# A change to a kernel

A Trainium2 kernel in raw Bass. Each change is traced through the code before it is run; then its result is given, and at the end why.

## The inputs

From the reference program:

~~~python
D_MODEL = 1024
BATCH = 1
SEQ = 1024
DEPTH = 1
D_MIX = D_MODEL
RET_WIDTH = D_MIX // 2
RET_HEADS = 4
RET_HEAD_DIM = RET_WIDTH // RET_HEADS
RET_CHUNK = 128
ROPE_BASE = 10000.0
SSM_WIDTH = D_MIX - RET_WIDTH
SSM_GROUP = 16
SSM_GROUPS = SSM_WIDTH // SSM_GROUP
SSM_STATE = 64
DT_MIN = 1e-3
DT_MAX = 1e-1
D_FF = 4 * D_MODEL
NORM_EPS = 1e-6
IN_COLS = 4 * RET_WIDTH + SSM_WIDTH
_first_inputs = first_inputs
CTX_LEN = 256
GRID_W = 64
D_SSM = D_MODEL
SSM_HEADDIM = 64
SSM_HEADS = D_SSM // SSM_HEADDIM
SSM_GROUPS_2 = 2
D_STATE = 128
D_CONV = 5
CHUNK = 128
D_POOL = D_MODEL
POOL_WINDOWS = (2, 4, 8, 16)
POOL_GROUP = D_POOL // len(POOL_WINDOWS)
D_MIX_2 = D_SSM + D_POOL
D_XBC = D_SSM + 2 * SSM_GROUPS_2 * D_STATE
D_IN_PROJ = D_SSM + D_XBC + 2 * SSM_HEADS + D_POOL
D_FF_2 = 4 * D_MODEL
EPS = 1e-6
IN_SPLITS = (D_SSM, D_SSM + D_XBC, D_SSM + D_XBC + 2 * SSM_HEADS)
_first_inputs_2 = second_inputs
_narrow_inputs = second_inputs
_drawn_inputs = setup_inputs
def setup_inputs(seed=0):
    out = dict(first_inputs(seed))
    for name, value in second_inputs(seed + 1).items():
        if name != "x":
            out[name + "_2"] = value
    return out
def setup_inputs(seed=0):
    import zlib
    import numpy as np
    out = dict(_drawn_inputs(seed))
    spreads = {}
    factors = {}
    for name, (base, spread) in spreads.items():
        noise = np.random.default_rng([zlib.crc32(name.encode()), seed]).standard_normal(out[name].shape)
        drawn = base * np.exp(spread * noise) if base else spread * noise
        out[name] = __import__('jax').numpy.asarray(drawn.astype(out[name].dtype))
    for name, factor in factors.items():
        out[name] = (out[name] * factor).astype(out[name].dtype)
    return out
~~~

## The kernel

This version passes the check below. Parts that the changes do not touch are left out, as marked.

~~~python
import math
from contextlib import ExitStack
import numpy as np
import concourse.bass as bass
from concourse import mybir
# ... lines 6 to 11 stand in the diff
SEQ = 1024
KT = D_MODEL // P
NC = SEQ // P
HALF = 512
LINE = 64
# ... lines 17 to 22 left out
GROUP_CH = 16
STEP = P // GROUP_CH
# ... lines 25 to 27 left out
GT = GPT // 2
D_FF = 4096
HID = 4
# ... lines 31 to 33 left out
CTX = 256
CC = CTX // P
TOK2 = CTX + SEQ
SSM_HEADS = 16
HDIM = 64
NGRP = 2
HPG = SSM_HEADS // NGRP
XBC_TILES = 12
TAPS = 5
GRID_W = 64
ROWS = SEQ // GRID_W
WINDOWS = (2, 4, 8, 16)
EDGE = max(WINDOWS) // 2
# ... lines 47 to 71 left out
IDENT, CENTER, TRI_LE, TRI_GE, TRI_GT, TRI_LT = range(6)
# ... lines 73 to 76 left out
MLP_TILES = (MLP_STEPS + 2) * STEP_TILES
ADA_TILES = 48
XBC_END = P1_TILES + P2_TILES + MLP_TILES + XBC_TILES
# ... lines 80 to 85 left out
    def link(self, ins):
        self.n += 1
        ins.then_inc(self.sem, 1)
        self.eng.wait_ge(self.sem, self.base + self.n)
# ... lines 90 to 98 left out
def bc(ap, dim, n):
    ap = ap.unsqueeze(dim)
    shape = list(ap.shape)
    shape[dim] = n
    return ap.broadcast_to(shape)
class Kit:
    pass
def placed(nc, ctx, k, names=""):
    at = [k.low_at]
    def sb(name, shape, dt=F32, high=False):
        size = -(-4 * math.prod(shape[1:]) // LINE) * LINE
        if high or at[0] + size > k.low_at + LOW_BYTES:
            sb.at = nc.sbuf_base
            return ctx.enter_context(nc.sbuf_tensor(name + names, shape, dt))
        sb.at, at[0] = at[0], at[0] + size
        return nc.alloc_sbuf_tensor_at(name + names, shape, dt, offset=sb.at)
    return sb
def open_kit(nc, ctx, d):
    k = Kit()
    def sb(name, shape, dt=F32):
        return ctx.enter_context(nc.sbuf_tensor(name, shape, dt))
    def sem(name):
        return ctx.enter_context(nc.semaphore(name))
    k.wstream = d.wstream
    k.ps = ctx.enter_context(nc.psum_tensor("ps", [P, 8, HALF], F32))
    k.w_raw = sb("w_raw", [P, 2, KT * P])
    k.mats = sb("mats", [P, 6, P])
    k.vecs = sb("vecs", [P, VEC_COLS])
    k.zeros = sb("zeros", [P, 1])
    k.mean_col, k.head_col, k.eps = sb("mean_col", [P, 1]), sb("head_col", [P, 1]), sb("eps", [P, 1])
    k.fold_col = sb("fold_col", [P, 1])
    k.c_silu = sb("c_silu", [P, KT, 2])
    k.ada_w = sb("ada_w", [P, KT * P])
# ... lines 132 to 142 left out
    k.pair_free = [sem("pair_free0"), sem("pair_free1")]
# ... lines 144 to 172 left out
        ins = pe.matmul(o, w_lo, a_hi[:, c], start=False, stop=last)
    return ins
def tile_products(pe, k, s, hi, lo, outs, kts=KT, at=0, kt0=0, opens=True, closes=True):
    for kt in range(kts):
        c = slice(at + kt * P, at + (kt + 1) * P)
        ins = products(pe, k.w_hi[:, s, c], k.w_lo[:, s, c], hi[:, kt0 + kt, :], lo[:, kt0 + kt, :], outs,
                       opens and kt == 0, closes and kt == kts - 1)
# ... lines 180 to 182 left out
def gemm(pe, k, n, s, uses, hi, lo, outs=None):
    pe.wait_ge(k.w_split, n + 1)
    pe.wait_ge(k.pair_free[s], uses)
    tile_products(pe, k, s, hi, lo, outs or both_halves(k, s)).then_inc(k.tile_done, 1)
def phase1(nc, k, d):
    with ExitStack() as ctx:
        sb = placed(nc, ctx, k)
        def sem(name):
            return ctx.enter_context(nc.semaphore(name))
# ... lines 192 to 204 left out
        hs = sb("hs", [P, 2, GT, STEP, GROUP_CH])
# ... lines 206 to 238 left out
        X = [k.ps[:, 4:6, :], k.ps[:, 6:8, :]]
        Xf = [x.rearrange("p a b -> p (a b)") for x in X]
        pair = [k.ps[:, 2 * s:2 * s + 2, :].rearrange("p a b -> p (a b)") for s in range(2)]
# ... lines 242 to 248 left out
        def _(sp):
# ... lines 250 to 259 left out
            sp.dma_start(k.mats[:, :, :], d.mats.rearrange("m p c -> p m c")).then_inc(const_in, 16)
# ... lines 261 to 464 left out
        def _(act):
            def step_sizes(i):
                act.wait_ge(prm_in, 16 * (i + 1))
                act.activation(sm[:, 0, :], prm[:, PRM["ldt"][0]:PRM["ldt"][1]], ACT.Exp).then_inc(dt_ready, 1)
            def parameters_act(i):
                act.wait_ge(mag_ready, i + 1)
                act.activation(sm[:, 3, :], sm[:, 2, :], ACT.Exp).then_inc(exps_ready, 1)
                act.activation(sm[:, 4, :], sm[:, 2, :], ACT.Exp, scale=float(STEP)).then_inc(exps_ready, 1)
# ... lines 473 to 489 left out
            act.activation(yc[:, :], Xf[0], ACT.Copy).then_inc(x_parts, 1)
# ... lines 491 to 605 left out
        def _(dve):
            ch = Chain(dve, dve_chain)
            tt, ts, stt = dve.tensor_tensor, dve.tensor_scalar, dve.scalar_tensor_tensor
# ... lines 609 to 801 left out
            def weights(i):
# ... lines 803 to 882 left out
def signals(nc, ctx, stage, names):
    return {n: ctx.enter_context(nc.semaphore(f"{stage}_{n}")) for n in names.split()}
# ... lines 885 to 892 left out
    def __init__(self, nc, ctx, name, k, w, gain, following=None, loads=False):
# ... lines 894 to 971 left out
        w, cols = self.w, half_of(h)
# ... lines 973 to 979 left out
        w, cols = self.w, slice(h * HC, (h + 1) * HC)
# ... lines 981 to 985 left out
        k, w, cols = self.k, self.w, half_of(h)
# ... lines 987 to 998 left out
        w, bias, cols = self.w, self.following[1], half_of(h)
# ... lines 1000 to 1007 left out
        k, w, cols = self.k, self.w, half_of(h)
# ... lines 1009 to 1049 left out
        ins = tile_products(pe, k, q, hi, lo, [(k.ps[:, 2 * q + h, :], half_of(h))], kts=KT // 2, at=part * (KT // 2) * P,
                            kt0=kt0, opens=part == 0, closes=part == 1)
# ... lines 1052 to 1134 left out
def phase2(nc, ctx, k, d, w, turn):
# ... lines 1136 to 1139 left out
    X, Xf = aux(k)
    pair = [k.ps[:, 2 * q:2 * q + 2, :].rearrange("p a b -> p (a b)") for q in range(2)]
# ... lines 1142 to 1182 left out
    def scalar(act):
        def high(t):
            act.activation(w.a_hi[:, t, :], ret[t][:, :], ACT.Copy).then_inc(s["mhi"], 1)
# ... lines 1186 to 1190 left out
        def out(i):
            q = i % 2
            act.wait_ge(k.pair_free[q], base // 2 + i // 2 + 1)
            act.activation(w.g_hi[:, i, :], w.mix[:, q, :], ACT.Copy).then_inc(s["yhi"], 1)
# ... lines 1195 to 1201 left out
        act.activation(yc[:, :], Xf[1], ACT.Copy).then_inc(s["centred"], 1)
# ... lines 1203 to 1212 left out
        def take(m, h):
            n, q = out0 + h * KT + m, m % 2
            act.wait_ge(k.tile_done, n + 1)
            act.activation(w.mix[:, m, half_of(h)], k.ps[:, 2 * q + h, :], ACT.Copy).then_inc(k.pair_free[q], 1)
# ... lines 1217 to 1219 left out
    def vector(dve):
        tt = dve.tensor_tensor
# ... lines 1222 to 1224 left out
        def glu(i):
# ... lines 1226 to 1230 left out
            tt(w.mix[:, q, :], pair[q], w.acc[:, :], ALU.mult).then_inc(k.pair_free[q], 1)
# ... lines 1232 to 1259 left out
        ch.link(dve.scalar_tensor_tensor(out=k.mod[:, m, :], in0=k.md[:, first:first + KT, who], scalar=1.0,
                                         in1=k.vecs[:, slice(*VEC[norm])], op0=ALU.add, op1=ALU.mult))
# ... lines 1262 to 1265 left out
def mlp_phase(nc, ctx, k, d, w, base, name, before, turn, ada=False, out=None, ahead=False):
# ... lines 1267 to 1269 left out
    if ada:
        ada_rows = w.place("ada_rows", [P, 3, P])
        ada_sum = w.place("ada_sum", [P, HID, 3, P])
        ada_w = [k.ada_w, w.place("ada_w", [P, KT * P])]
    xs = [ctx.enter_context(nc.semaphore(f"{name}_aux_free{q}")) for q in range(2)]
    rows_done, ada_done = (ctx.enter_context(nc.semaphore(f"{name}_{n}")) for n in ("ada_rows_done", "ada_done"))
    X, Xf = aux(k)
    pair = [k.ps[:, 2 * q:2 * q + 2, :].rearrange("p a b -> p (a b)") for q in range(2)]
# ... lines 1278 to 1309 left out
    def tensor(pe):
# ... lines 1311 to 1336 left out
        def half_step(first, h, other):
            n0, g0 = tile_base(first, h), hidden_uses(first, h)
            cols = half_of(h)
            for t in range(HID):
                n, q = n0 + t, t % 2
                outs = [(k.ps[:, 2 * q + h, :], cols)]
# ... lines 1343 to 1406 left out
    def scalar(act):
# ... lines 1408 to 1410 left out
        def rows_summed(i):
            act.wait_ge(rows_done, i)
            act.activation(ada_rows[:, :, :].rearrange("p m c -> p (m c)"), X[0][:, 0, 0:3 * P], ACT.Copy,
                           scale=float(D_MODEL)).then_inc(xs[0], 1)
# ... lines 1415 to 1427 left out
        def half_step(first, h, other, own):
# ... lines 1429 to 1438 left out
            def high(t):
                act.wait_ge(s["square"], g0 + t + 1)
                act.activation(w.g_hi[:, t, cols], w.tmp[:, t % 2, cols], ACT.Copy).then_inc(s["hhi"], 1)
# ... lines 1442 to 1492 left out
        def step(i, sums):
            n = BODY + i * per
            for t in range(HID):
                act.wait_ge(k.tile_done, n + t + 1)
                act.wait_ge(s["hlo"], i * HID + (2 * HID + max(t - 1, 0)))
                act.activation(w.tmp[:, t % 2, :], pair[t % 2], ACT.Relu).then_inc(k.pair_free[t % 2], 1)
                if sums:
                    modulations_summed(i, t)
                act.wait_ge(s["square"], i * HID + (2 * HID + t + 1))
                act.activation(w.g_hi[:, t, :], w.tmp[:, t % 2, :], ACT.Copy).then_inc(s["hhi"], 1)
# ... lines 1503 to 1521 left out
    def vector(dve):
        ch = Chain(dve, s["chain"])
        tt = dve.tensor_tensor
        def half_step(first, h, other, own):
# ... lines 1526 to 1528 left out
            def square(t):
                dve.wait_ge(k.pair_free[t % 2], (n0 + t) // 2 + 1)
                tmp = w.tmp[:, t % 2, cols]
                tt(tmp, tmp, tmp, ALU.mult).then_inc(s["square"], 1)
# ... lines 1533 to 1592 left out
        def weighted(i, t, who, at, first_sum):
            done = at * KT if at < HID else HID * KT + (at - HID) * 2 * KT
            dve.wait_ge(ada_in[at % 2], i * (ROUND_TILES // 2 * 16) + (at // 2 + 1) * 16)
            for kt in range(KT):
                for c in range(who):
                    sums, weights = ada_sum[:, t, first_sum + c, :], ada_w[at % 2][:, kt * P:(kt + 1) * P]
# ... lines 1599 to 1605 left out
        def step(i, sums):
            n = BODY + i * per
            for t in range(HID):
                dve.wait_ge(k.pair_free[t % 2], BODY // 2 + i * (per // 2) + t // 2 + 1)
                tt(w.tmp[:, t % 2, :], w.tmp[:, t % 2, :], w.tmp[:, t % 2, :], ALU.mult).then_inc(s["square"], 1)
# ... lines 1611 to 1617 left out
            for t in range(HID):
# ... lines 1619 to 1622 left out
                tt(w.mix[:, 2 * t, :], w.mix[:, 2 * t, :], pair[q], ALU.add).then_inc(k.pair_free[q], 1)
# ... lines 1624 to 1638 left out
ALL_C = NC + CC
XS0 = 4
PAD = TAPS // 2
RAW_X, RAW_C = 0, SEQ + 2 * PAD
RAW_COLS = TOK2 + 4 * PAD
# ... lines 1644 to 1646 left out
SC_FORE, SC_REAR, SC_HEAD, SC_T, SC_S = 0, P, 2 * P, 2 * P + 16, 2 * P + 17
SCAN_COLS = 2 * P + 19
# ... lines 1649 to 1651 left out
    pass
def open_scan(nc, ctx, k):
    v = Scan()
    v.place = sb = placed(nc, ctx, k)
    v.a_hi, v.a_lo = k.a_hi, k.a_lo
# ... lines 1657 to 1667 stand in the diff
        def sb(n, shape, dt=F32):
            return ctx.enter_context(nc.sbuf_tensor(n, shape, dt))
        regions = [k.ps[:, 3 * q:3 * q + 3, :].rearrange("p a b -> p (a b)") for q in range(2)]
        c_hi, c_lo = sb("hc_hi", [P, KT, CTX], F32R), sb("hc_lo", [P, KT, CTX], F32R)
        raw = sb("raw4", [P, RAW_COLS])
        dt, dta = sb("dt", [P, ALL_C, 32]), sb("dta", [P, ALL_C, 32])
        sums = sb("sums4", [P, NC, 2, 2, 2, SSM_HEADS], F32R)
        cv = sb("cv4", [P, 2, CONV_COLS])
        wdt_raw = k.ada_w[:, 0:KT * 32]
        WDT = KT * 32
        wdt_hi, wdt_lo = sb("wdt_hi", [P, WDT + 96], F32R), sb("wdt_lo", [P, WDT + 96], F32R)
# ... lines 1679 to 1684 stand in the diff
        acc = raw[:, 0:CTX]
# ... lines 1686 to 1692 stand in the diff
        t_done, t_free = [s["t_done0"], s["t_done1"]], [s["t_free0"], s["t_free1"]]
        ident = k.mats[:, IDENT, :]
        block = ctx.enter_context(nc.Block())
        @block.sync
        def _(sp):
            sp.dma_start(cx, d.ctxT).then_inc(s["x_in"], 16)
            sp.dma_start(v.rows[:, :], d.head_rows).then_inc(s["const"], 16)
            sp.dma_start(v.consts[:, :], d.scan_consts).then_inc(s["scan_in"], 16)
            sp.dma_start(wdt_raw, d.w_dt.rearrange("p t h -> p (t h)")).then_inc(s["const"], 16)
            stream_load(sp, k, B0 + 4, XBC_END + 4)
        @block.gpsimd
        def _(pool):
            stream_split(pool, k, B0 + 2, XBC_END + 2)
        @block.tensor
        def _(pe):
            def token_part(n, q, uses, halves=(0, 1)):
# ... lines 1709 to 1711 left out
                outs = [(regions[q][:, h * HALF:(h + 1) * HALF], slice(h * HALF, (h + 1) * HALF)) for h in halves]
# ... lines 1713 to 1766 left out
            token_part(n + XS0, 0, n // 2 + XS0 // 2)
            pe.wait_ge(s["dta_ready"], 1)
            pe.matmul(k.ps[:, 6, 0:160], k.mats[:, TRI_LE, :], dta[:, :, 0:16], start=True, stop=True)
            pe.matmul(k.ps[:, 6, 160:320], k.mats[:, TRI_GE, :], dta[:, :, 16:32], start=True, stop=True)\
              .then_inc(s["acs_mm"], 1)
            pe.matmul(k.ps[:, 7, 0:320], k.mean_col[:, 0:1].broadcast_to([P, P]), dta[:, :, :].rearrange("p c h -> p (c h)"),
                      start=True, stop=True).then_inc(s["tot_mm"], 1)
            context_part(0).then_inc(k.tile_done, 1)
            pe.wait_ge(s["evac_ready"], 3)
            for q in range(2):
                pe.wait_ge(s["silu"], 2 * (q + 1))
                transposes(0, q, v.bc[:, q, :], False)
            def value_transposes(j):
                for q in range(2):
                    pe.wait_ge(s["silu"], 2 * (XS0 + 2 * j + q + 1))
                    transposes(j + 1, q, cv[:, q, :], True)
            tile(n + XS0 + 1, 1, n // 2 + XS0 // 2)
            with pe.Fori(0, PAIRS - 1) as j:
                tile(n + XS0 + 2 + 2 * j, 0, n // 2 + XS0 // 2 + 1 + j)
# ... lines 1786 to 1793 stand in the diff
            ins.then_inc(s["sums_rows"], 1)
            value_transposes(PAIRS - 1)
        @block.scalar
        def _(act):
# ... lines 1798 to 1800 left out
            act.activation(wdt_hi[:, 0:WDT], wdt_raw, ACT.Copy).then_inc(s["wdt_hi"], 1)
# ... lines 1802 to 1807 left out
            def raw_out(n, q, j2, context=True):
                x0, split = RAW_X + PAD, SEQ if context else SEQ // 2
                act.wait_ge(k.tile_done, n + 1)
                act.wait_ge(s["conv"], j2)
                act.activation(raw[:, x0:x0 + split], regions[q][:, 0:split], ACT.Copy).then_inc(s["raw_ready"], 1)
                act.wait_ge(s["raw_ready"], j2 + 1)
# ... lines 1814 to 1819 left out
            def silu_out(j2, q, x_out, c_out):
                act.wait_ge(s["conv"], j2 + 1)
                act.activation(x_out, cv[:, q, 0:SEQ], ACT.Silu).then_inc(s["silu"], 1)
                act.activation(c_out, cv[:, q, CV_C:CV_C + CTX], ACT.Silu).then_inc(s["silu"], 1)
            def token_rows(j, q, cols):
                for m, (c0, c1) in enumerate(((0, 4), (4, 8), (8, 10))):
                    b = (3 * q + m) % 2
                    act.wait_ge(t_done[b], 3 * j + (3 * q + m) // 2 + 1)
                    act.activation(v.tok[:, c0:c1, cols], k.ps[:, 6 + b, 0:(c1 - c0) * P]
                                   .rearrange("p (c n) -> p c n", n=P), ACT.Copy).then_inc(t_free[b], 1)
            act.wait_ge(s["padded"], 1)
            def first_silu(i):
                silu_out(i, i % 2, v.bc[:, i, 0:SEQ], v.bc[:, i, SEQ:TOK2])
            def output_silu(i):
                half = SEQ // 2
                act.wait_ge(s["conv"], i + 1)
                for h in range(2):
                    act.activation(v.bc[:, i, h * half:(h + 1) * half], cv[:, i % 2, h * half:(h + 1) * half], ACT.Silu)\
                       .then_inc(s["silu"], 1)
# ... lines 1839 to 1845 left out
            act.activation(dt_rows[:, SEQ:TOK2], dt_ctx, ACT.Copy).then_inc(s["dt_rows"], 1)
            first_silu(1)
            act.wait_ge(s["dt_abs"], 1)
            act.activation(spl[:, 1, :], spl[:, 1, :], ACT.Exp).then_inc(s["dt_exp"], 1)
            act.activation(v.rows[:, 32:64], v.rows[:, 32:64], ACT.Exp).then_inc(s["a_exp"], 1)
            raw_out(B0 + 2, 0, 2, False)
            act.wait_ge(s["dt_done"], 1)
            act.activation(v.e_acs[:, :, :], v.acs[:, :, :], ACT.Exp).then_inc(s["evac_ready"], 1)
            act.activation(v.w_st[:, :, :], v.w_st[:, :, :], ACT.Exp).then_inc(s["evac_ready"], 1)
            act.activation(v.e_tot[:, :, :].rearrange("p c h -> p (c h)"), k.ps[:, 7, 0:320], ACT.Exp, scale=1.0 * D_MODEL)\
               .then_inc(s["evac_ready"], 1)
# ... lines 1857 to 1874 left out
            act.activation(inv_dt, log_dt, ACT.Exp, scale=-1.0).then_inc(s["log_out"], 1)
# ... lines 1876 to 1880 left out
        def _(dve):
            ch = Chain(dve, s["chain"])
            tt, ts, stt = dve.tensor_tensor, dve.tensor_scalar, dve.scalar_tensor_tensor
# ... lines 1884 to 1890 left out
            tt(wdt_lo[:, 0:WDT], wdt_raw, wdt_hi[:, 0:WDT].bitcast(F32), ALU.subtract).then_inc(s["wdt_ready"], 1)
# ... lines 1892 to 1908 left out
            dve.memset(raw[:, :], 0.0).then_inc(s["padded"], 1)
            def steps():
# ... lines 1911 to 1916 left out
                stt(out=e, in0=x, scalar=-1.0, in1=x, op0=ALU.mult, op1=ALU.min).then_inc(s["dt_abs"], 1)
# ... lines 1918 to 1932 left out
                tt(dta[:, :, :], dt[:, :, :], bc(v.rows[:, 32:64], 1, ALL_C), ALU.mult).then_inc(s["chain"], 1)
                ch.n += 1
                dve.wait_ge(s["chain"], ch.n)
                ts(dta[:, :, :], dta[:, :, :], -1.0, None, ALU.mult).then_inc(s["dta_ready"], 1)
            def convolve(i, q, tap, bias, evacuated, cols=CONV_COLS):
                out = cv[:, q, 0:cols]
                dve.wait_ge(s["raw_ready"], i + 1)
# ... lines 1940 to 1945 left out
                ins.then_inc(s["conv"], 1)
            w0, b0 = VEC["conv_w"][0], VEC["conv_b"][0]
            def first_tiles(i):
                if i >= 2:
                    dve.wait_ge(s["silu"], 2 * (i - 1))
                convolve(i, i % 2, lambda m: k.vecs[:, w0 + TAPS * i + m:w0 + TAPS * i + m + 1],
                         k.vecs[:, b0 + i:b0 + i + 1], B0 // 2 + i // 2 + 1, CONV_COLS if i < NGRP else SEQ)
            dve.wait_ge(s["padded"], 1)
# ... lines 1954 to 1961 left out
            stt(out=v.w_st[:, :, :], in0=k.ps[:, 7, 0:320].rearrange("p (c h) -> p c h", h=32), scalar=1.0 * D_MODEL,
                in1=v.acs[:, :, :], op0=ALU.mult, op1=ALU.subtract).then_inc(s["dt_done"], 1)
            first_tiles(2)
            dve.wait_ge(s["evac_ready"], 2)
# ... lines 1966 to 1971 stand in the diff
                    i = XS0 + 2 * j + q
                    dve.wait_ge(s["silu"], 2 * (i - 1))
                    dve.wait_ge(t_done[q], 3 * j + 2 + q)
                    convolve(i, q, lambda m, i=i: k.vecs[:, bass.ds(i * TAPS + (w0 + m), 1)],
                             k.vecs[:, bass.ds(i + b0, 1)], B0 // 2 + XS0 // 2 + 1 + j)
# ... lines 1977 to 1983 left out
            ch.mark(split_sums(0, by_direction(v.acs[:, 0:NC, :])))
            dve.wait_ge(s["log_out"], 2)
            ch.link(tt(inv_dt, inv_dt, dt[:, 0:NC, :], ALU.mult))
            ch.link(stt(out=log_dt, in0=inv_dt, scalar=-1.0, in1=log_dt, op0=ALU.add, op1=ALU.add))
# ... lines 1988 to 2000 stand in the diff
        def sb(n, shape, dt=F32):
            return ctx.enter_context(nc.sbuf_tensor(n, shape, dt))
        def over(n, tile):
            return nc.alloc_sbuf_tensor_at(n, [P, SEQ], F32, offset=k.a_at + tile * SEQ * 4)
        state, y_even, xw = (sb(n, [P, SEQ]) for n in ("state5", "y5", "xw5"))
        big = sb("big5", [P, 4, SEQ])
        pad = sb("pad5", [P, ROWS * (GRID_W + 2 * EDGE)])
        spare = v.tok[:, NC:ALL_C, :].rearrange("p a b -> p (a b)")
        state_f = v.bc[:, :, SEQ:TOK2]
        u_pad = big[:, 0:2, :].rearrange("p a (r c) -> p (a r) c", c=GRID_W)
        u_mid = u_pad[:, EDGE:EDGE + ROWS, :]
        back_tmp = big[:, 2, :]
        area = big[:, 3, :].rearrange("p (r c) -> p r c", r=ROWS)
        sums_r = spare[:, 0:(ROWS + 2 * EDGE) * GRID_W].rearrange("p (r c) -> p r c", c=GRID_W)
        sums_c = spare[:, 0:ROWS * (GRID_W + 2 * EDGE)].rearrange("p (r c) -> p r c", r=ROWS)
        c_pad = pad[:, :].rearrange("p (r c) -> p r c", r=ROWS)
        pooled = c_pad[:, :, EDGE:EDGE + GRID_W]
# ... lines 2018 to 2028 stand in the diff
        y_in, y_out = [s["y_in0"], s["y_in1"]], [s["y_out0"], s["y_out1"]]
        X, Xf = aux(k)
# ... lines 2031 to 2038 stand in the diff
        def heads(ap):
            return ap.rearrange("p (h n) -> p h n", h=SSM_HEADS)
        def values(c):
            return heads(v.tok[:, c, VAL:VAL + D_MODEL])
        def per_head(buf, c, r, n=HDIM):
            return bc(buf[:, c, SSM_HEADS * r:SSM_HEADS * (r + 1)], 2, n)
        @block.sync
        def _(sp):
            stream_load(sp, k, XBC_END + 4, UZ_END + 4)
# ... lines 2048 to 2061 left out
        def _(pool):
            pool.memset(big[:, 0:2, :], 0.0).then_inc(s["cleared"], 1)
            pool.memset(pad[:, :], 0.0).then_inc(s["cleared"], 1)
            stream_split(pool, k, XBC_END + 2, UZ_END + 2)
        @block.tensor
        def _(pe):
# ... lines 2068 to 2072 left out
            def ctx_states(first, cs):
                for m, c in enumerate(cs):
                    pe.wait_ge(s["xw_ready"], first + m + 1)
                    pe.wait_ge(x_free[m], first // 2)
                    add_state(X[m], c, ctx_values[first + m])
            def off(q, c):
                for g in range(NGRP):
                    ins = pe.matmul(X[q][:, g, :], v.bc[:, NGRP + g, c * P:(c + 1) * P], state[:, g * HALF:(g + 1) * HALF],
# ... lines 2081 to 2084 left out
            for i in range(NC):
# ... lines 2086 to 2088 left out
                off(0, c)
                pe.wait_ge(s["xw_ready"], back + i + 1)
                add_state(X[1], c)
                for q in range(0 if i else 1, 2):
                    n = XBC_END + 2 * i + q
# ... lines 2094 to 2127 stand in the diff
                for g in range(NGRP):
# ... lines 2129 to 2147 stand in the diff
            for i in range(NC):
# ... lines 2149 to 2155 stand in the diff
        @block.scalar
        def _(act):
            def load_area(g):
                act.dma_start(big[:, 3, :], d.pool_area[g, :, :]).then_inc(s["area_in"], 16)
            def rows_out(i, t):
                act.wait_ge(s["pooled"], i + 1)
# ... lines 2162 to 2168 stand in the diff
                ins.then_inc(s["moving_ready"], 1)
            load_area(KT // 2 - 1)
            act.wait_ge(s["cleared"], 2)
            for i in range(NC):
                c, t = NC - 1 - i, KT - 1 - i
                n = XBC_END + 2 * i
                act.wait_ge(s["y_ready"], i + 1)
                act.dma_start(d.y_tok[c, :, :], y_even[:, :]).then_inc(s["y_back"], 16)
                act.wait_ge(k.tile_done, n + 1)
                act.wait_ge(s["pooled"], i)
                act.activation(u_mid, pair[0].rearrange("p (r c) -> p r c", r=ROWS), ACT.Copy).then_inc(k.pair_free[0], 1)
# ... lines 2180 to 2183 left out
                act.activation(stage[:, :], pair[1], ACT.Silu).then_inc(k.pair_free[1], 1)
                act.wait_ge(k.pair_free[1], n // 2 + 1)
                act.dma_start(d.z_scr[i, :, :], stage[:, :]).then_inc(s["z_out"], 16)
                if i < NC - 1:
                    rows_out(i, t)
                if t % 2 == 0 and t:
                    load_area(t // 2 - 1)
# ... lines 2191 to 2211 stand in the diff
            for i in range(NC):
                if i + 1 < NC:
                    exps(i + 1)
                    copy_cb(i + 1)
                    if i + 2 < NC:
                        make_moving(i + 2)
                if i < SPLIT_EARLY:
                    act.wait_ge(s["d_in"], 16 * (i + 1))
                    act.activation(v.a_hi[:, i, :], stage[:, :], ACT.Copy).then_inc(s["dhi"], 1)
# ... lines 2221 to 2227 left out
        def _(dve):
            ch = Chain(dve, s["chain"])
            tt = dve.tensor_tensor
            def weigh(c, r, out=xw[:, :]):
                tt(heads(out), values(c), per_head(v.w_st, c, r), ALU.mult).then_inc(s["xw_ready"], 1)
# ... lines 2233 to 2244 left out
            def pool_tile(i):
# ... lines 2246 to 2248 left out
                dve.wait_ge(k.pair_free[0], XBC_END // 2 + i + 1)
# ... lines 2250 to 2258 left out
                doubling(u_pad, sums_r, lambda b, a, n: b[:, a:a + n, :] if b is not c_pad else pooled, ROWS, c_pad)
                doubling(c_pad, sums_c, lambda b, a, n: b[:, :, a:a + n], GRID_W, sums_c)
                dve.wait_ge(s["area_in"], 16 * (i // 2 + 1))
                ch.link(tt(pooled, sums_c[:, :, at:at + GRID_W], area, ALU.mult))
                tt(pooled, pooled, u_mid, ALU.subtract).then_inc(s["pooled"], 1)
            fore, rear = (NC, NC + 1), (ALL_C - 1, ALL_C - 2)
            for m, (c, r) in enumerate([(c, 0) for c in fore] + [(c, 1) for c in rear]):
# ... lines 2266 to 2268 left out
            from_ctx(0, fore, 0)
            ch.link(dve.tensor_copy(state_f, state[:, :].rearrange("p (a n) -> p a n", a=4)))
            from_ctx(1, rear, CC)
            weigh(NC - 1, 1)
# ... lines 2273 to 2279 stand in the diff
                tt(y_even[:, :], y_even[:, :], back_tmp, ALU.add).then_inc(s["y_ready"], 1)
                dve.wait_ge(s["x_done"], back + BWD_JOBS * i + 2)
                sum_state(c, 1, 1)
                if c:
                    weigh(c - 1, 1)
                pool_tile(i)
            dve.wait_ge(s["pooled"], KT)
# ... lines 2287 to 2296 stand in the diff
                tt(y_of[i % 2], y_of[i % 2], Xf[(i + 1) % 2], ALU.add).then_inc(s["y_ready"], 1)
# ... lines 2298 to 2324 stand in the diff
            last_sum(NC - 1)
def phase6(nc, ctx, k, d, w, turn):
    s = signals(nc, ctx, "p6", "d_in0 d_in1 d_in2 dhi dlo y_in z_in pool_out pmhi plo x_done x_free0 x_free1 sq added sums "
                               "root inv row raw hi lo")
    part = Engines()
    X, Xf = aux(k)
    pair = [k.ps[:, 2 * q:2 * q + 2, :].rearrange("p a b -> p (a b)") for q in range(2)]
    x_free = [s["x_free0"], s["x_free1"]]
    ident = k.mats[:, IDENT, :]
    PG = KT // NGRP
# ... lines 2335 to 2339 left out
    outs = [k.ps[:, 0:2, :], k.ps[:, 2:4, :], X[0], X[1]]
    DONE = 2
    flat = [o.rearrange("p a b -> p (a b)") for o in outs]
# ... lines 2343 to 2415 left out
    def scalar(act):
        def pooled_high(t):
            pool_products_done(act, t // 2 * 2 + 1)
            act.activation(w.a_hi[:, t, :], flat[t % FIRST], ACT.Copy, scale=vec("pool_scale", t)).then_inc(s["pmhi"], 1)
        for t in range(DONE):
            pooled_high(t)
        for j, t in enumerate(LATE):
            act.wait_ge(d_in[j], 16)
            act.activation(w.a_hi[:, t, :], late_buf[j], ACT.Copy).then_inc(s["dhi"], 1)
# ... lines 2425 to 2432 left out
        def pooled_part(m):
            q = m % 2
            act.wait_ge(k.tile_done, PM0 + m + 1)
            if m == PG - 1:
                act.wait_ge(s["sums"], NGRP)
            act.activation(w.mix[:, m, :], pair[q], ACT.Copy).then_inc(k.pair_free[q], 1)
# ... lines 2439 to 2442 left out
        def high(t):
            act.wait_ge(s["raw"], t + 1)
            act.activation(w.xr[:, t, :], w.tmp[:, t % 2, :], ACT.Copy).then_inc(s["hi"], 1)
# ... lines 2446 to 2462 left out
    def vector(dve):
        tt, stt = dve.tensor_tensor, dve.scalar_tensor_tensor
# ... lines 2465 to 2530 left out
    d.rope, d.head_consts, d.mats, d.pool_area = (arrays[n] for n in ("rope", "head_consts", "mats", "pool_area"))
    d.wstream, d.ada_w, d.w_dt = (arrays[n] for n in ("wstream", "ada_w", "w_dt"))
    d.xT, d.ctxT, d.vecs, d.prm = (arrays[n] for n in ("xT", "ctxT", "vecs", "prm"))
    d.d_rows, d.head_rows, d.scan_consts = arrays["d_rows"], arrays["head_rows"], arrays["scan_consts"]
# ... lines 2535 to 2565 left out
def tile_of(w, m, rows=slice(None)):
    w = w[rows, m * P:(m + 1) * P]
    return w.reshape(-1, P, P).transpose(1, 0, 2).reshape(P, -1)
def weight_stream(a):
# ... lines 2570 to 2577 left out
    def mlp(w1, w2):
        for b in (0, *range(MLP_STEPS), MLP_STEPS - 1):
            for m in range(HID):
                yield tile_of(w1, b * HID + m)
            rows = slice(b * HID * P, (b + 1) * HID * P)
# ... lines 2583 to 2598 left out
def shape_constants():
# ... lines 2600 to 2618 left out
    mats = np.zeros((6, P, P), f)
    mats[IDENT] = np.eye(P)
    mats[CENTER] = np.eye(P) - 1.0 / P
    mats[TRI_LE] = idx[:, None] <= idx[None, :]
    mats[TRI_GE] = idx[:, None] >= idx[None, :]
    mats[TRI_GT] = idx[:, None] > idx[None, :]
    mats[TRI_LT] = idx[:, None] < idx[None, :]
# ... lines 2626 to 2650 left out
    o["ada_w"] = np.stack([tile_of(a["w_ada_2"][0], m) for m in order + order[:2]])
# ... lines 2652 to 2688 left out
~~~

## The check

Each version is built for the chip and then run in the instruction-level simulator with its race detector on. The run must end, and the outputs must be finite and agree with the reference within bounds. A version can fail by a data race, a semaphore race, a deadlock, NaN or inf, wrong values, a read of memory that it has not written, or a refusal by the build. The simulator fills memory that was never written with NaN and refuses most reads of bytes that still belong to an earlier tile. The race detector takes semaphore waits and drains, with what follows from them, as order. Queue order serves between TensorE's matmuls and transposes, except in the row-tile case below; on another engine it does not order a compute instruction's write after an earlier compute instruction's read, whatever the distance. It also counts as data races, when nothing orders them, two engines on one PSUM bank and 32-partition quadrant, reads included; two matmuls from different row tiles of one tiling mode into one bank and quadrant; and two Pool instructions in which different Q7 cores both read or both write the same 16 partitions, the cores being counted from each operand's start partition. A wait on an engine's compute instruction covers its earlier compute instructions. Most reads of SBUF or PSUM bytes last written under another tensor's name are refused, padding included.

## Change 1, to the kernel above

~~~diff
--- before.py
+++ after.py
@@ -6,6 +6,7 @@
 from concourse.alu_op_type import AluOpType as ALU
 F32 = mybir.dt.float32
 F32R = mybir.dt.float32r
+I32 = mybir.dt.int32
 ACT = mybir.ActivationFunctionType
 P = 128
 D_MODEL = 1024
@@ -1657,11 +1658,12 @@
     v.tok = sb("tok", [P, ALL_C, (XBC_TILES - 2) * P])
     v.bc = sb("bcT", [P, 4, TOK2])
     v.l_rows, v.x_rows = sb("l_rows", [P, SEQ], F32R), sb("x_rows", [P, SEQ])
-    v.consts, v.square = sb("scan_consts", [P, SCAN_COLS]), sb("scan_square", [P, 3, P], F32R)
+    v.consts = sb("scan_consts", [P, SCAN_COLS])
     v.acs = k.ada_w[:, KT * 32:KT * 32 + ALL_C * 32].rearrange("p (c h) -> p c h", h=32)
     v.e_acs = sb("e_acs", [P, ALL_C, 32])
     v.e_tot, v.w_st = sb("e_tot", [P, ALL_C, 32]), sb("w_st", [P, ALL_C, 32])
     v.rows = sb("head_rows", [P, 80])
+    v.own = sb("own_weight", [P, NC, SSM_HEADS])
     return v
 def phase4(nc, k, d, v):
     with ExitStack() as ctx:
@@ -1679,6 +1681,10 @@
         col, rcol = sb("col4", [P, CC]), sb("rcol4", [P, CC])
         spl = v.bc[:, 2, 0:3 * ALL_C * 32].rearrange("p (j n) -> p j n", j=3)
         dt_rows = v.bc[0:32, 3, :]
+        own_bc = [[(0, NC, v.x_rows[:, :])],
+                  [(0, 3, k.ada_w[:, KT * P - 3 * P:KT * P]), (3, 5, wdt_raw), (5, 7, dta[:, 0:NC, :].rearrange("p c h -> p (c h)")),
+                   (7, NC, v.own[:, :, :].rearrange("p c h -> p (c h)"))]]
+        own_sums = regions[1][:, SEQ:SEQ + NGRP * NC]
         dt_ctx = regions[0][0:32, TOK2:TOK2 + CTX]
         cx = v.tok[:, 0:KT, 0:CTX]
         ctx_sq = cv[:, :, :].rearrange("p a n -> p (a n)")[:, 0:KT * CTX].rearrange("p (t n) -> p t n", t=KT)
@@ -1686,7 +1692,7 @@
         log_dt, inv_dt = (v.bc[:, g, SEQ:TOK2].rearrange("p (c h) -> p c h", h=32) for g in (2, 3))
         s = signals(nc, ctx, "p4", "log_in log_out sums_ready sums_rows scan_in const x_in chain sq added sums root inv row hraw hhi hlo wdt_hi wdt_tail wdt_ready "
                                    "dt_raw dt_copied dt_rows dt_abs dt_exp dta_ready acs_mm tot_mm dt_done a_exp e_ready "
-                                   "evac_ready raw_ready conv silu padded t_done0 t_done1 t_free0 t_free1")
+                                   "own_in own_out evac_ready raw_ready conv silu padded t_done0 t_done1 t_free0 t_free1")
         B0 = P1_TILES + P2_TILES + MLP_TILES
         row, ctx_sums = regions[1][:, TOK2:TOK2 + CTX], regions[0][:, TOK2:TOK2 + CC]
         PAIRS = (XBC_TILES - XS0) // 2
@@ -1786,8 +1792,15 @@
                 value_transposes(j)
                 tile(n + XS0 + 3 + 2 * j, 1, n // 2 + XS0 // 2 + 1 + j)
             gemm(pe, k, XBC_END, 0, XBC_END // 2, v.a_hi, v.a_lo)
+            pe.wait_ge(k.pair_free[1], XBC_END // 2)
+            pe.wait_ge(s["own_in"], len(own_bc[0]) + len(own_bc[1]))
+            for g in range(NGRP):
+                for c0, c1, home in own_bc[g]:
+                    for c in range(c0, c1):
+                        ins = pe.matmul(own_sums[:, g * NC + c:g * NC + c + 1], home[:, (c - c0) * P:(c - c0 + 1) * P],
+                                        k.mean_col[:, :], start=True, stop=True)
+            ins.then_inc(s["own_out"], 1)
             pe.wait_ge(s["sums_ready"], 1)
-            pe.wait_ge(k.pair_free[1], XBC_END // 2)
             for c in range(NC):
                 ins = pe.transpose(regions[1][:, c * P:(c + 1) * P],
                                    sums[:, c, :, :, :, :].bitcast(F32).rearrange("p d a b h -> p (d a b h)"), ident)
@@ -1966,6 +1979,10 @@
             tt(v.w_st[:, :, :], v.w_st[:, :, :], dt[:, :, :], ALU.mult).then_inc(s["e_ready"], 1)
             ts(inv_dt, dt[:, 0:NC, :], TINY, None, ALU.max).then_inc(s["log_in"], 1)
             first_tiles(3)
+            dve.wait_ge(s["silu"], 2 * XS0)
+            for g in range(NGRP):
+                for c0, c1, home in own_bc[g]:
+                    tt(home, v.bc[:, g, c0 * P:c1 * P], v.bc[:, NGRP + g, c0 * P:c1 * P], ALU.mult).then_inc(s["own_in"], 1)
             with dve.Fori(0, PAIRS) as j:
                 ch.enter(j, 2 * (TAPS - 1))
                 for q in range(2):
@@ -1988,13 +2005,18 @@
             ch.link(tt(log_dt, v.acs[:, 0:NC, :], log_dt, ALU.subtract))
             split_sums(1, by_direction(log_dt)).then_inc(s["sums_ready"], 1)
             dve.wait_ge(s["scan_in"], 16)
-            dve.tensor_copy(v.square[:, 0, :], k.mats[:, IDENT, :]).then_inc(s["chain"], 1)
-            dve.tensor_copy(v.square[:, 1:3, :], v.consts[:, 0:2 * P].rearrange("p (r t) -> p r t", r=2)).then_inc(s["chain"], 1)
+            dve.wait_ge(s["own_out"], 1)
+            for g in range(NGRP):
+                hs = slice(g * HPG, (g + 1) * HPG)
+                rear = slice(SSM_HEADS + g * HPG, SSM_HEADS + (g + 1) * HPG)
+                ch.link(tt(v.own[:, :, hs], dt[:, 0:NC, rear], bc(own_sums[:, g * NC:(g + 1) * NC], 2, HPG), ALU.mult))
+            ch.link(stt(out=v.own[:, :, :], in0=v.own[:, :, :], scalar=1.0 * D_MODEL,
+                        in1=bc(v.rows[:, 64:64 + SSM_HEADS], 1, NC), op0=ALU.mult, op1=ALU.add))
             dve.wait_ge(s["sums_rows"], 1)
             kind = [v.consts[:, SC_T + m:SC_T + m + 1] for m in range(3)]
             ts(v.x_rows[:, :], regions[1][:, 0:SEQ], kind[0], kind[1], ALU.mult, ALU.add).then_inc(s["chain"], 1)
             ts(v.l_rows[:, :], regions[1][:, 0:SEQ], kind[2], kind[0], ALU.mult, ALU.add).then_inc(s["chain"], 1)
-            ch.n += 4
+            ch.n += 2
             dve.wait_ge(s["chain"], ch.base + ch.n)
 def phase5(nc, k, d, v):
     with ExitStack() as ctx:
@@ -2018,11 +2040,10 @@
         fore_tmp, cb = pad[:, 0:SEQ], pad[:, SEQ:SEQ + NGRP * P].rearrange("p (g t) -> p g t", g=NGRP)
         y_odd = over("y_odd5", KT - 3)[:, :]
         moving = sb("moving5", [P, SSM_HEADS, P], F32R)
-        weights = [spare[:, 0:SEQ], spare[:, SEQ:2 * SEQ]]
         y_of = [y_even[:, :], y_odd]
         ctx_values = [xw, y_even, big[:, 2, :], xw]
         stage = k.ada_w
-        s = signals(nc, ctx, "p5", "chain xw_ready moving_ready d_done e_ready e_sum w_ready cb_done cb_ready off_done fore_ready fore_added "
+        s = signals(nc, ctx, "p5", "chain xw_ready moving_ready d_done chosen e_ready w_ready cb_done cb_ready off_done fore_ready fore_added "
                                    "st_done state_ready diag_done y_ready y_back y_out0 y_out1 y_in0 y_in1 z_out d_out "
                                    "d_in dhi dlo x_done x_free0 x_free1 cleared area_in pooled")
         x_free = [s["x_free0"], s["x_free1"]]
@@ -2031,8 +2052,7 @@
         pair = [k.ps[:, 2 * q:2 * q + 2, :].rearrange("p a b -> p (a b)") for q in range(2)]
         VAL = NGRP * P
         BWD_JOBS = 2
-        EXPS = 2 * NGRP
-        ident_r, masks = v.square[:, 0, :], [v.square[:, 1 + r, :] for r in range(2)]
+        after = v.consts[:, SC_FORE:SC_FORE + P].bitcast(I32)
         back = 2 * CC
         fwd = back + BWD_JOBS * NC
         block = ctx.enter_context(nc.Block())
@@ -2094,34 +2114,40 @@
                     gemm(pe, k, n, q, n // 2, v.a_hi, v.a_lo)
             def here(i):
                 return slice(i * P, (i + 1) * P)
-            def exponents(i):
+            def exponents(i, g):
                 pe.wait_ge(s["moving_ready"], i + 1)
-                for j in range(EXPS):
-                    g, r, use = j // 2, j % 2, EXPS * i + j
-                    if use >= 2:
-                        pe.wait_ge(s["e_ready"], use - 1)
-                    if i and j == 0:
-                        pe.wait_ge(s["cb_ready"], i)
-                    rows = slice(r * P // 2, (r + 1) * P // 2)
-                    outs = [k.ps[:, 2 * r + b, :].rearrange("p (h t) -> p h t", t=P) for b in range(2)]
-                    for out in outs:
-                        pe.matmul(out, ident_r, bc(masks[r], 1, HPG // 2), start=True, stop=False)
-                    for b, out in enumerate(outs):
-                        at = g * HPG + b * HPG // 2
-                        ins = pe.matmul(out, v.l_rows[rows, here(i)], moving[rows, at:at + HPG // 2, :], start=False, stop=True)
-                    ins.then_inc(s["d_done"], 1)
+                if i or g:
+                    pe.wait_ge(s["e_ready"], NGRP * i + g)
+                if i and g == 0:
+                    pe.wait_ge(s["cb_ready"], i)
+                for b in range(2):
+                    at = g * HPG + b * HPG // 2
+                    for r in range(2):
+                        rows = slice(r * P // 2, (r + 1) * P // 2)
+                        ins = pe.matmul(k.ps[:, 2 * r + b, :].rearrange("p (h t) -> p h t", t=P), v.l_rows[rows, here(i)],
+                                        moving[rows, at:at + HPG // 2, :], start=True, stop=True)
+                ins.then_inc(s["d_done"], 1)
             def products_cb(i):
-                pe.wait_ge(s["e_ready"], EXPS * i + 3)
+                pe.wait_ge(s["chosen"], NGRP * (i + 1))
                 for g in range(NGRP):
-                    ins = pe.matmul(k.ps[:, 0, g * P:(g + 1) * P], v.bc[:, g, here(i)], v.bc[:, NGRP + g, here(i)],
+                    ins = pe.matmul(k.ps[:, 2, g * P:(g + 1) * P], v.bc[:, g, here(i)], v.bc[:, NGRP + g, here(i)],
                                     start=True, stop=True)
                 ins.then_inc(s["cb_done"], 1)
+            def own_chunk(i, g):
+                pe.wait_ge(s["w_ready"], NGRP * i + g + 1)
+                for h in range(g * HPG, (g + 1) * HPG):
+                    cols = slice(h % HPG * P, (h % HPG + 1) * P)
+                    ins = pe.matmul(Xf[(i + 1) % 2][:, h * HDIM:(h + 1) * HDIM], big[:, i % 2 * NGRP + g, cols],
+                                    v.tok[:, i, VAL + h * HDIM:VAL + (h + 1) * HDIM], start=True, stop=True)
+                return ins
             def forward(i):
                 y_at, st_at = (i + 1) % 2, i % 2
                 pe.wait_ge(s["state_ready"], i + 1)
                 for g in range(NGRP):
                     ins = pe.matmul(X[y_at][:, g, :], v.bc[:, NGRP + g, here(i)], state[:, half_of(g)], start=True, stop=True)
                 ins.then_inc(s["off_done"], 1)
+                if i + 1 < NC:
+                    exponents(i + 1, 0)
                 pe.wait_ge(s["xw_ready"], back + NC + i + 1)
                 if i:
                     pe.wait_ge(s["y_ready"], NC + i)
@@ -2129,19 +2155,16 @@
                     ins = pe.matmul(X[st_at][:, g, :], v.tok[:, i, g * P:(g + 1) * P], xw[:, half_of(g)], start=True, stop=True)
                 ins.then_inc(s["st_done"], 1)
                 if i + 1 < NC:
-                    exponents(i + 1)
+                    exponents(i + 1, 1)
+                pe.wait_ge(s["fore_ready"], i + 1)
+                own_chunk(i, 0)
+                if i + 1 < NC:
                     products_cb(i + 1)
-                pe.wait_ge(s["fore_ready"], i + 1)
-                for h in range(SSM_HEADS):
-                    g, cols = h // HPG, slice(h % HPG * P, (h % HPG + 1) * P)
-                    if h % HPG == 0:
-                        pe.wait_ge(s["w_ready"], 2 * i + g + 1)
-                    ins = pe.matmul(Xf[y_at][:, h * HDIM:(h + 1) * HDIM], weights[g][:, cols],
-                                    v.tok[:, i, VAL + h * HDIM:VAL + (h + 1) * HDIM], start=True, stop=True)
-                ins.then_inc(s["diag_done"], 1)
+                own_chunk(i, 1).then_inc(s["diag_done"], 1)
             for q in range(2):
                 pe.wait_ge(k.pair_free[q], UZ_END // 2)
-            exponents(0)
+            for g in range(NGRP):
+                exponents(0, g)
             products_cb(0)
             for q in range(2):
                 pe.wait_ge(x_free[q], fwd // 2)
@@ -2149,7 +2172,7 @@
                 forward(i)
             pe.wait_ge(k.w_split, UZ_END + 1)
             pe.wait_ge(s["dlo"], 2)
-            pe.wait_ge(s["e_ready"], EXPS * NC)
+            pe.wait_ge(s["e_ready"], NGRP * NC)
             for e in range(2):
                 tile_products(pe, k, UZ_END % 2, v.a_hi, v.a_lo, [(k.ps[:, 2 * e + h, :], half_of(h)) for h in range(2)],
                               kts=2, at=e * 2 * P)
@@ -2162,7 +2185,7 @@
                 act.dma_start(d.u_scr[t, :, :].rearrange("p (r c) -> p r c", r=ROWS), pooled).then_inc(s["d_out"], 16)
             def make_moving(i):
                 if i:
-                    act.wait_ge(s["d_done"], EXPS * i)
+                    act.wait_ge(s["d_done"], NGRP * i)
                 for h in range(SSM_HEADS):
                     ins = act.activation(moving[:, h, :], v.x_rows[:, i * P:(i + 1) * P], ACT.Copy,
                                          scale=v.consts[:, SC_HEAD + h:SC_HEAD + h + 1])
@@ -2191,21 +2214,20 @@
                 if i == 0:
                     make_moving(0)
             def exps(i):
-                for j in range(EXPS):
-                    g, r = j // 2, j % 2
-                    act.wait_ge(s["d_done"], EXPS * i + j + 1)
-                    if i:
-                        act.wait_ge(s["w_ready"], 2 * (i - 1) + g + 1)
-                    else:
-                        act.wait_ge(s["pooled"], KT)
-                    act.activation(big[:, j, :], pair[r], ACT.Exp).then_inc(s["e_ready"], 1)
+                if i >= 2:
+                    act.wait_ge(s["diag_done"], i - 1)
+                else:
+                    act.wait_ge(s["pooled"], KT)
+                for g in range(NGRP):
+                    act.wait_ge(s["chosen"], NGRP * i + g + 1)
+                    act.activation(big[:, i % 2 * NGRP + g, :], pair[0], ACT.Exp).then_inc(s["e_ready"], 1)
             def copy_cb(i):
                 act.wait_ge(s["cb_done"], i + 1)
                 if i:
                     act.wait_ge(s["w_ready"], 2 * i)
                 else:
                     act.wait_ge(s["d_out"], 16 * KT)
-                act.activation(pad[:, SEQ:SEQ + NGRP * P], k.ps[:, 0, 0:NGRP * P], ACT.Copy).then_inc(s["cb_ready"], 1)
+                act.activation(pad[:, SEQ:SEQ + NGRP * P], k.ps[:, 2, 0:NGRP * P], ACT.Copy).then_inc(s["cb_ready"], 1)
             exps(0)
             copy_cb(0)
             make_moving(1)
@@ -2273,7 +2295,7 @@
             for i in range(NC):
                 c = NC - 1 - i
                 dve.wait_ge(s["y_back"], 16 * i)
-                ch.link(tt(heads(y_even[:, :]), values(c), bc(v.rows[:, 64:64 + SSM_HEADS], 2, HDIM), ALU.mult))
+                ch.link(tt(heads(y_even[:, :]), values(c), bc(v.own[:, c, :], 2, HDIM), ALU.mult))
                 dve.wait_ge(s["x_done"], back + BWD_JOBS * i + 1)
                 tt(heads(back_tmp), heads(Xf[0]), per_head(v.e_acs, c, 1), ALU.mult).then_inc(x_free[0], 1)
                 dve.wait_ge(x_free[0], back // 2 + i + 1)
@@ -2287,10 +2309,10 @@
             dve.wait_ge(x_free[1], fwd // 2)
             dve.tensor_copy(state[:, :].rearrange("p (a n) -> p a n", a=4), state_f).then_inc(s["state_ready"], 1)
             weigh(0, 0)
-            def add_decays(i):
-                for g in range(NGRP):
-                    dve.wait_ge(s["e_ready"], EXPS * i + 2 * g + 2)
-                    tt(big[:, 2 * g, :], big[:, 2 * g, :], big[:, 2 * g + 1, :], ALU.add).then_inc(s["e_sum"], 1)
+            def choose(i, g):
+                dve.wait_ge(s["d_done"], NGRP * i + g + 1)
+                fore, rear = (p.rearrange("p (h t) -> p h t", h=HPG) for p in pair)
+                dve.copy_predicated(fore, bc(after, 1, HPG), rear).then_inc(s["chosen"], 1)
             def last_sum(i):
                 dve.wait_ge(s["diag_done"], i + 1)
                 dve.wait_ge(s["fore_added"], i + 1)
@@ -2298,27 +2320,33 @@
                 if i < SPLIT_EARLY:
                     dve.wait_ge(s["dhi"], i + 1)
                     tt(v.a_lo[:, i, :], stage[:, :], v.a_hi[:, i, :].bitcast(F32), ALU.subtract).then_inc(s["dlo"], 1)
+            for g in range(NGRP):
+                choose(0, g)
             for i in range(NC):
-                add_decays(i)
+                dve.wait_ge(s["cb_ready"], i + 1)
+                for g in range(NGRP):
+                    dve.wait_ge(s["e_ready"], NGRP * i + g + 1)
+                    decays = big[:, i % 2 * NGRP + g, :].rearrange("p (h t) -> p h t", h=HPG)
+                    tt(decays, decays, bc(cb[:, g, :], 1, HPG), ALU.mult).then_inc(s["w_ready"], 1)
                 if i:
                     last_sum(i - 1)
-                dve.wait_ge(s["cb_ready"], i + 1)
-                for g in range(NGRP):
-                    dve.wait_ge(s["e_sum"], 2 * i + g + 1)
-                    tt(weights[g].rearrange("p (h t) -> p h t", h=HPG), big[:, 2 * g, :].rearrange("p (h t) -> p h t", h=HPG),
-                       bc(cb[:, g, :], 1, HPG), ALU.mult).then_inc(s["w_ready"], 1)
                 dve.wait_ge(s["off_done"], i + 1)
                 if i:
                     dve.wait_ge(s["y_ready"], NC + i)
                 else:
                     dve.wait_ge(s["d_out"], 16 * KT)
                 tt(heads(fore_tmp), heads(Xf[(i + 1) % 2]), per_head(v.e_acs, i, 0), ALU.mult).then_inc(s["fore_ready"], 1)
+                if i + 1 < NC:
+                    choose(i + 1, 0)
                 dve.wait_ge(y_in[i % 2], 16 * (i // 2 + 1))
                 dve.wait_ge(s["fore_ready"], i + 1)
                 tt(y_of[i % 2], y_of[i % 2], fore_tmp, ALU.add).then_inc(s["fore_added"], 1)
-                dve.wait_ge(s["st_done"], i + 1)
+                dve.wait_ge(s["off_done"], i + 1)
                 dve.wait_ge(s["state_ready"], i + 1)
                 ch.link(tt(heads(state[:, :]), heads(state[:, :]), per_head(v.e_tot, i, 0), ALU.mult))
+                if i + 1 < NC:
+                    choose(i + 1, 1)
+                dve.wait_ge(s["st_done"], i + 1)
                 tt(state[:, :], state[:, :], Xf[i % 2], ALU.add).then_inc(s["state_ready"], 1)
                 if i + 1 < NC:
                     weigh(i + 1, 0)
~~~

### Trace

1. Hunks in order.
- `I32` is added.
- `open_scan` drops `v.square` (1536 bytes per partition) and adds `v.own` [P, 8, 16] (512 bytes).
- Phase 4 adds `own_bc` homes in `x_rows`, `ada_w`, `dta` and `v.own`, `own_sums` in PSUM, and semaphores `own_in`/`own_out`.
- PE gets 16 N=1 matmuls, and the `pair_free[1]` wait moves ahead of them.
- DVE gets five products, then the `v.own` computation. The square copies go and `ch.n += 4` becomes `+= 2`.
- Phase 5 drops `weights`, `masks` and `e_sum`, and adds `chosen` and the mask `after`.
- `exponents(i, g)` has no mask matmul. `products_cb` moves to bank 2, and the matmuls are split by `own_chunk`.
- ACT writes `big[:, i % 2 * NGRP + g]`. `choose` uses `copy_predicated`, and DVE multiplies in place.

2. Homes: are sizes and ranges right? Group 0 has 8 chunks in `x_rows` (1024 columns). Group 1 has `ada_w` 640:1024 (3 chunks), `wdt_raw` 0:256 (2), `dta[:, 0:8]` 256 columns (2) and `v.own` 128 columns (1). `v.acs` occupies `ada_w` 256:576, so it is untouched. All homes are F32, like `mean_col`.

3. Are the old readers of the homes finished? `wdt_raw` is read by the ACT and DVE splits, whose results feed the dt products that DVE later consumes. `dta` is read by the matmuls raising `acs_mm` and `tot_mm`. The last of these writes bank 7, which DVE reads for `v.w_st` before `first_tiles(2)`. The waits at 1954 to 1961 are left out, but those PSUM reads need them. Each home keeps its own tensor name.

4. Inputs: `dve.wait_ge(s["silu"], 2 * XS0)` is 8. `first_silu(0..1)` gives 4 and `output_silu(2..3)` gives 4, so all four `v.bc` token rows are ready. Could the wait stall? `conv` 4 is already issued by `first_tiles(3)`, and the old loop needed silu 8 for i=5. Only an ACT order needing `conv` 5 before silu 8 would stall. The ACT lines 1857 to 1874 are left out; the printed order is `first_silu(1)` before `raw_out(B0 + 2, 0, 2, False)`, which waits only for `conv` 2.

5. PE side: `own_in` must reach 1+4=5, and DVE raises it five times. `own_sums` is `regions[1]` column 1024 onward, bank 5 columns 0 to 15. The `pair_free[1]` wait precedes it. The transposes write banks 3 and 4 while DVE reads bank 5, so no bank is shared. Each start flag clears bits, not data, and no product accumulates. PE's `own_out` depends on nothing DVE does after its wait for it.

6. Values: `mean_col` times the `D_MODEL` scale gives 1, as in the `e_tot` line. So `v.own` is dt_rear · (B·C) + D, with rear columns 16:32, matching `per_head(..., 1)`. That is the rear diagonal which the old sum of two exponentials had and the selection drops. The DVE operation has one PSUM input, `own_sums`. DVE waits for `own_out` before overwriting the `v.own` and `x_rows` homes. Chain count: three links count themselves and the two row operations add 2, which fits `ch.n += 2`.

7. `copy_predicated(fore, bc(after, 1, HPG), rear)`: mask from SBUF, data from PSUM banks 2-3, output to banks 0-1. That is one PSUM tensor input and a 4-byte output. The shapes are all [128, 8, 128]. The mask is the bits of the FORE additive mask, nonzero where s > t, provided the allowed entries are +0.0. If the host formed them as a negative number times zero, -0.0 would be a nonzero integer. The lines 2626 to 2650 that build it are left out, so this cannot be closed. Unselected large exponents never reach Exp.

8. `exponents` row tiles: r=0 writes banks 0 and 1, r=1 writes banks 2 and 3, so different row tiles never share a bank. Every bank is written with start=True.

9. First trip by hand. PE `exponents(0,0)` gives d_done 1; `choose(0,0)` gives chosen 1; ACT Exp gives e_ready 1; `exponents(0,1)` gives d_done 2, then chosen 2. `products_cb(0)` may then write bank 2 while ACT reads banks 0-1, which are disjoint. `copy_cb(0)` gives cb_ready 1, and DVE gives w_ready 1 and 2.
`forward(0)` gives off_done 1. `exponents(1,0)` needs e_ready 2 and cb_ready 1, giving d_done 3. PE then issues the state product and waits for e_ready 3, needing chosen 3. DVE supplies that after `fore_ready` 1. `exponents(1,1)` gives d_done 4; `choose(1,1)` gives chosen 4 before DVE waits for `st_done` 1. `own_chunk(0,0)`, `products_cb(1)` and `own_chunk(0,1)` follow, with diag_done 1. No cycle.

10. Middle trip, i=3: `exps(4)` needs diag_done 3, so chunk 2, the last user of slots 0 and 1, is finished. ACT waits for chosen 9 and 10, from DVE trip 3. `copy_cb(4)` waits for w_ready 8, the last use of the old `cb`. `make_moving(5)` waits for d_done 10. `last_sum(2)` on DVE trip 3 waits for diag_done 3, already issued by `forward(2)`.
The state multiply now waits for `off_done`: the only PE reader of `state` is the off product, so that suffices. `xw` is rewritten only after `st_done`. The state add follows its linked multiply.

11. Last trip, i=7: no further choose. The final `tile_products` write banks 0 to 3. Is `copy_cb(7)`'s read of bank 2 finished? `own_chunk(7, 1)` waits for w_ready 16, which DVE issues after `cb_ready` 8. The e_ready wait is 16. Both close the banks.

12. First use of `big` 2 and 3 by `exps(1)`: ACT waited for `pooled` KT, and DVE had consumed `back_tmp` and `area` before that increment. Net space shrinks by 1024 bytes. Phase 4 gains two semaphores; phase 5 swaps `e_sum` for `chosen`.

13. Weighing: no certain fault was found. The riskiest access is the predicated copy with float mask bits; its banks are closed by `chosen` and `e_ready`, while the sign of zero rests on hidden constants. Next is the ACT order around silu 8. The forecast is a pass, with wrong values as the main alternative.

Verdict before the run: it passes the check (chance of passing: 77 in 100).

### Result

The version passed the check. It also gave the right result on a Trainium2 chip.

## Why change 1 passed

A near version failed with a data race:

~~~text
PsumBankConflict: PSUM bank conflict (core 0): Activation READ(ps) and the earlier PE WRITE(ps) both use PSUM bank 5, partitions 0-31, and nothing orders them: the earlier instruction is PE instruction #5895 and engine Activation is only synchronized with PE instructions through #5879.
Prior Instruction I-9101 :  PE Matmult out=[dt.float32@ps_set+2831:[[4096, 128], [1, 1]]] in=[dt.float32@mean_col_set:[[1, 128], [1, 1]], dt.float32@tok_8511_set+9984:[[12800, 128], [1, 128]]] start_tensor_calc=True stop_tensor_calc=True tile_size=(128, 128) tile_position=(0, 0)  update:S[p4_own_out]++1
[cut]
~~~

From that version to this one (the hunks that bear on the fault; one other is left out):

~~~diff
--- before.py
+++ after.py
@@ -1682,6 +1682,8 @@
         spl = v.bc[:, 2, 0:3 * ALL_C * 32].rearrange("p (j n) -> p j n", j=3)
         dt_rows = v.bc[0:32, 3, :]
-        own_bc = [v.tok[:, 0:NC, (XBC_TILES - 3 - g) * P:(XBC_TILES - 2 - g) * P] for g in range(NGRP)]
-        own_sums = regions[1][:, TOK2:TOK2 + NGRP * NC]
+        own_bc = [[(0, NC, v.x_rows[:, :])],
+                  [(0, 3, k.ada_w[:, KT * P - 3 * P:KT * P]), (3, 5, wdt_raw), (5, 7, dta[:, 0:NC, :].rearrange("p c h -> p (c h)")),
+                   (7, NC, v.own[:, :, :].rearrange("p c h -> p (c h)"))]]
+        own_sums = regions[1][:, SEQ:SEQ + NGRP * NC]
         dt_ctx = regions[0][0:32, TOK2:TOK2 + CTX]
         cx = v.tok[:, 0:KT, 0:CTX]
@@ -1786,10 +1788,4 @@
                     transposes(j + 1, q, cv[:, q, :], True)
             tile(n + XS0 + 1, 1, n // 2 + XS0 // 2)
-            pe.wait_ge(s["own_in"], NGRP)
-            for g in range(NGRP):
-                for c in range(NC):
-                    ins = pe.matmul(own_sums[:, g * NC + c:g * NC + c + 1], own_bc[g][:, c, :], k.mean_col[:, :],
-                                    start=True, stop=True)
-            ins.then_inc(s["own_out"], 1)
             with pe.Fori(0, PAIRS - 1) as j:
                 tile(n + XS0 + 2 + 2 * j, 0, n // 2 + XS0 // 2 + 1 + j)
@@ -1797,6 +1793,13 @@
                 tile(n + XS0 + 3 + 2 * j, 1, n // 2 + XS0 // 2 + 1 + j)
             gemm(pe, k, XBC_END, 0, XBC_END // 2, v.a_hi, v.a_lo)
+            pe.wait_ge(k.pair_free[1], XBC_END // 2)
+            pe.wait_ge(s["own_in"], len(own_bc[0]) + len(own_bc[1]))
+            for g in range(NGRP):
+                for c0, c1, home in own_bc[g]:
+                    for c in range(c0, c1):
+                        ins = pe.matmul(own_sums[:, g * NC + c:g * NC + c + 1], home[:, (c - c0) * P:(c - c0 + 1) * P],
+                                        k.mean_col[:, :], start=True, stop=True)
+            ins.then_inc(s["own_out"], 1)
             pe.wait_ge(s["sums_ready"], 1)
-            pe.wait_ge(k.pair_free[1], XBC_END // 2)
             for c in range(NC):
                 ins = pe.transpose(regions[1][:, c * P:(c + 1) * P],
~~~

The easiest place to break was bank 5. `regions[1]` starts at bank 3, so `own_sums = regions[1][:, SEQ:SEQ + NGRP * NC]` is bank 5, columns 0 to 15, where ACT's reads of an earlier x tile's context columns can still be running.

The near version put the sums at `TOK2`, and 2560 + 256 + 15 = 2831, the message's `ps_set+2831`. It ran them right after `tile(n + XS0 + 1, 1, ...)`, with only `pe.wait_ge(s["own_in"], NGRP)` in front. That covers DVE's products, not ACT's reads of that tile. The message names an Activation READ and a PE WRITE on bank 5; the read is likely that tile's context evacuation, whose line is left out.

Moving the columns alone would not help, since both places are bank 5. The sums now follow the last tile and come after `pe.wait_ge(k.pair_free[1], XBC_END // 2)`, which covers every earlier use of `regions[1]`. The products then wait in `x_rows`, `ada_w`, `dta` and `v.own` instead of `tok` columns that later token copies fill.

The deciding rule is the checker's, shown by the message and matched by the Trainium skill's PSUM page: two engines on one bank and quadrant need an order, even at different columns.

The trace in hindsight. The forecast was right. Step 5 decided it: it places `own_sums` in bank 5 and notes "The pair_free[1] wait precedes it", though it never says that the wait orders ACT's earlier reads of that bank.

Step 4 is false in "which waits only for `conv` 2": `raw_out(B0 + 2, 0, 2, False)` also waits for `tile_done` B0 + 3, then for `raw_ready` 3. The other counts hold on recount.

Step 4 leaned on the left-out ACT order, step 3 on left-out waits, and step 7 on the left-out mask constants. The pass settles for this run that silu 8 arrives and that the mask bits select correctly; the chip's right result agrees.

To carry over. When small matmuls are slipped into a spare part of a PSUM region between pipelined tiles, convert the columns to a bank and find the wait that covers the other engine's reads of that bank, not only the wait for the matmuls' inputs.
